# A change to a kernel

A Trainium2 kernel in Tile. Each change is traced through the code before it is run; then its result is given, and at the end why.

## The inputs

From the reference program:

~~~python
D_MODEL = 1024
BATCH = 1
SEQ = 256
DEPTH = 2
DEC_BATCH = 1
DEC_SEQ = 64
PAST_LEN = 256
CHUNK = 64
HEAD_DIM = 64
A_HEADS = D_MODEL // (2 * HEAD_DIM)
B_HEADS = D_MODEL // (2 * HEAD_DIM)
A_WIDTH = A_HEADS * HEAD_DIM
B_WIDTH = B_HEADS * HEAD_DIM
MIX_WIDTH = A_WIDTH + B_WIDTH
A_PAST_CHUNKS = 8
A_PAST = A_PAST_CHUNKS * CHUNK
A_BAND = A_PAST + CHUNK
REL_CLIP = 128
N_REL = 2 * REL_CLIP + 1
IDX_HEADS = 8
IDX_DIM = 64
TOPK_MAX = 256
Q_BLOCK = CHUNK
ROPE_THETA = 10000.0
D_FF = 4 * D_MODEL
LN_EPS = 1e-5
DN_ALPHA = (2 * DEPTH) ** 0.25
DN_BETA = (8 * DEPTH) ** -0.25
IN_SIZES = (A_WIDTH, A_WIDTH, A_WIDTH, B_WIDTH, B_WIDTH, B_WIDTH, IDX_HEADS * IDX_DIM, IDX_DIM, IDX_HEADS)
IN_WIDTH = 3 * A_WIDTH + 3 * B_WIDTH + IDX_HEADS * IDX_DIM + IDX_DIM + IDX_HEADS
kernel_name = 'hybrid_chunkband_dsa_streaming_encoder_step'
_drawn_inputs = setup_inputs
def setup_inputs(seed: int = 0) -> dict:
    key = jax.random.key(seed)
    ks = jax.random.split(key, 20)
    f32 = jnp.float32
    a_keep = min(A_PAST, PAST_LEN)
    x_prompt = jax.random.normal(ks[0], (BATCH, SEQ, D_MODEL), f32)
    x_sample = jax.random.normal(ks[1], (DEC_BATCH, DEC_SEQ, D_MODEL), f32)
    cache_a_k = jax.random.normal(ks[2], (DEPTH, DEC_BATCH, a_keep, A_HEADS, HEAD_DIM), f32)
    cache_a_v = jax.random.normal(ks[3], (DEPTH, DEC_BATCH, a_keep, A_HEADS, HEAD_DIM), f32) * DN_BETA
    cache_b_k = jax.random.normal(ks[4], (DEPTH, DEC_BATCH, PAST_LEN, B_HEADS, HEAD_DIM), f32)
    cache_b_v = jax.random.normal(ks[5], (DEPTH, DEC_BATCH, PAST_LEN, B_HEADS, HEAD_DIM), f32) * DN_BETA
    cache_b_kidx = jax.random.normal(ks[6], (DEPTH, DEC_BATCH, PAST_LEN, IDX_DIM), f32)
    v_a0 = 2 * A_WIDTH
    v_b0 = 3 * A_WIDTH + 2 * B_WIDTH
    col_scale = jnp.ones((IN_WIDTH,), f32).at[v_a0:v_a0 + A_WIDTH].set(DN_BETA).at[v_b0:v_b0 + B_WIDTH].set(DN_BETA)
    w_in = jax.random.normal(ks[7], (DEPTH, D_MODEL, IN_WIDTH), f32) * D_MODEL ** -0.5 * col_scale
    rel_bias = jax.random.normal(ks[8], (DEPTH, A_HEADS, N_REL), f32) * 0.5
    w_out = jax.random.normal(ks[9], (DEPTH, MIX_WIDTH, D_MODEL), f32) * MIX_WIDTH ** -0.5 * DN_BETA
    ln1_g = 1.0 + 0.05 * jax.random.normal(ks[10], (DEPTH, D_MODEL), f32)
    ln1_b = 0.02 * jax.random.normal(ks[11], (DEPTH, D_MODEL), f32)
    w_up = jax.random.normal(ks[12], (DEPTH, D_MODEL, D_FF), f32) * D_MODEL ** -0.5 * DN_BETA
    w_down = jax.random.normal(ks[13], (DEPTH, D_FF, D_MODEL), f32) * D_FF ** -0.5 * DN_BETA
    ln2_g = 1.0 + 0.05 * jax.random.normal(ks[14], (DEPTH, D_MODEL), f32)
    ln2_b = 0.02 * jax.random.normal(ks[15], (DEPTH, D_MODEL), f32)
    return {'x_prompt': x_prompt, 'x_sample': x_sample,
            'cache_a_k': cache_a_k, 'cache_a_v': cache_a_v,
            'cache_b_k': cache_b_k, 'cache_b_v': cache_b_v, 'cache_b_kidx': cache_b_kidx,
            'w_in': w_in, 'rel_bias': rel_bias, 'w_out': w_out,
            'ln1_g': ln1_g, 'ln1_b': ln1_b, 'w_up': w_up, 'w_down': w_down,
            'ln2_g': ln2_g, 'ln2_b': ln2_b}
def setup_inputs(seed=0):
    import zlib
    import numpy as np
    out = dict(_drawn_inputs(seed))
    spreads = {}
    factors = {'cache_a_k': 4.623, 'cache_a_v': 3.633, 'rel_bias': 4.458}
    for name, (base, spread) in spreads.items():
        noise = np.random.default_rng([zlib.crc32(name.encode()), seed]).standard_normal(out[name].shape)
        drawn = base * np.exp(spread * noise) if base else spread * noise
        out[name] = __import__('jax').numpy.asarray(drawn.astype(out[name].dtype))
    for name, factor in factors.items():
        out[name] = (out[name] * factor).astype(out[name].dtype)
    return out
~~~

## The kernel

This version passes the check below.

~~~python
from contextlib import ExitStack
from functools import partial
import numpy as np
import concourse.bass as bass
import concourse.tile as tile
from concourse import mybir
from concourse._compat import with_exitstack
from concourse.masks import make_identity
F32 = mybir.dt.float32
F32R = mybir.dt.float32r
AF = mybir.ActivationFunctionType
ALU = mybir.AluOpType
P = 128
DEPTH = 2
D = 1024
KD = D // P
TP = 256
TS = 64
T = TP + TS
TX = T + 2
HD = 64
NPAIR = 4
NKEY = 320
PAST = 256
DFF = 4096
NF = DFF // P
ALPHA = (2 * DEPTH) ** 0.25
EPS = 1e-5
WI_SCALE = float(np.float32((8 * 64) ** -0.5))
NEG = -1.0e30
TAKEN = -3.0e38
BARRED = -1.0e38
N_UNIT = 67
N_FIRST = 3
FIRST_W = 72 + 2 * P
N_DIST = 447
AHEAD = 4
N_DEFER = 7
N_OUTER = 2
N_SIDE = 4
N_WARM = 6
N_TAIL = 4
STORE = 10.0
TOKENS = slice(0, P), slice(P, 2 * P), slice(T - P, T)
WAIT = [{"lo": 3.4, "rope": 4.6, "scores": 3.4, "peaks": 0.0, "exps": 1.0, "normalise": 5.6, "turn": 3.0,
         "output": 2.0, "finish": 4.0, "value": 5.2, "keys": 6.0, "dots": 10.8, "clip": 0.0, "weigh": 0.2,
         "pick": 4.0, "a": 5.8, "measure": 6.6, "hidden": 4.4, "na": 3, "nb": 1, "pa": 0, "pb": 1, "turn_a": 8.2,
         "apply": 2.6, "renew": 6.2, "renew2": 1.2},
        {"lo": 3.4, "rope": 6.6, "scores": 5.6, "peaks": 0.0, "exps": 2.6, "normalise": 4.2, "turn": 25.8,
         "output": 3.8, "finish": 3.2, "value": 9.2, "keys": 3.0, "dots": 2.8, "clip": 0.0, "weigh": 2.8,
         "pick": 2.2, "a": 0.0, "measure": 3.2, "hidden": 4.0, "na": 2, "nb": 0, "pa": 0, "pb": 0, "turn_a": 5.0,
         "apply": 2.2, "renew": 8.6, "renew2": 1.2}]
IN_NAMES = ["ki0 qi0 qi3 qi2 qi1 qa0 qa1 va2 ka0 va1 ka1 va3 va0 ka3 qa3 ka2 qa2 qb0 kb0 qb3 kb3 qb1 kb1 kb2 qb2 "
            "vb2 vb3 vb1 vb0",
            "va1 va3 va2 va0 qa1 ka1 ka0 qa0 ki0 qi2 qi1 qi0 kb3 qi3 kb1 qa2 ka2 ka3 qa3 kb0 qb2 kb2 qb1 qb0 qb3 "
            "vb1 vb2 vb3 vb0"]
W_IN_ORDER = [[(n[:2], int(n[2])) for n in names.split()] for names in IN_NAMES]
W_IN_AT = {"qa": 0, "ka": 512, "va": 1024, "qb": 1536, "kb": 2048, "vb": 2560, "qi": 3072}
KI_AT = 3584
N_IN = len(W_IN_ORDER[0])
LAYER_UNITS = N_IN + 8 + 32 + 32
OUT_K_ORDER = list(range(8))
NEXT = 3 * 0.136
TURNED = np.concatenate([np.arange(h + 16 * b, h + 16 * b + 16) for b in range(2) for h in (0, HD // 2)])
PARTNER = [p ^ 16 for p in range(32)]
HALVES = [(h, slice(64 * h, 64 * h + 64)) for h in range(2)]
@with_exitstack
def encoder_step(ctx: ExitStack, tc: tile.TileContext, a: dict):
    nc = tc.nc
    ctx.enter_context(tc.manual_schedule())
    const = ctx.enter_context(tc.tile_pool(name="const", bufs=1))
    sb = ctx.enter_context(tc.tile_pool(name="sb", bufs=1))
    ps = ctx.enter_context(tc.tile_pool(name="ps", bufs=1, space=bass.MemoryType.PSUM))
    def ct(shape, name, dt=F32):
        return const.tile(shape, dt, name=name, tag=name)
    uid = [0]
    def st(shape, tag, bufs, dt=F32):
        uid[0] += 1
        return sb.tile(shape, dt, name=f"{tag}_{uid[0]}", tag=tag, bufs=bufs)
    def acc(tag, bufs):
        uid[0] += 1
        return ps.tile([P, 512], F32, name=f"{tag}_{uid[0]}", tag=tag, bufs=bufs)
    def main_acc():
        return acc("mm", 8 - N_SIDE)
    held = [0]
    def side_banks(n, fn, *args):
        if held[0] + n > N_SIDE:
            later(NEXT, fn, *args)
            return None
        held[0] += n
        return [acc("at", N_SIDE) for _ in range(n)]
    def release(n):
        held[0] -= n
    def unit(dt=F32, w=T):
        return st([P, 3 * P], "u", N_UNIT, dt)[:, :w]
    def temp(tag, bufs):
        return st([P, T], tag, bufs)
    clock = [0.0]
    agenda = []
    def later(dt, fn, *args):
        agenda.append((clock[0] + dt, len(agenda), fn, args))
    def advance(dt):
        clock[0] += dt
        while agenda:
            i = min(range(len(agenda)), key=lambda i: agenda[i][0])
            if agenda[i][0] > clock[0]:
                break
            _, _, fn, args = agenda.pop(i)
            fn(*args)
    def put(out, t):
        later(STORE, nc.sync.dma_start, out, t)
    def flush():
        while agenda:
            advance(NEXT)
    units = []
    for i in range(DEPTH):
        at_ki = W_IN_ORDER[i].index(("ki", 0))
        units += [(i, None if s == at_ki else s - (s > at_ki)) for s in range(LAYER_UNITS)]
    raw = {}
    split = {}
    at = {"raw": 0, "split": 0}
    def load_raw(i):
        l, c = units[i]
        if c is None:
            t = st([P, 2, KD, P], "raw", 3)
            nc.sync.dma_start(t[:, 0, :, :72], a["w_ki"][l])
            raw[i] = t[:, 0, :, :72]
        elif c % 2 == 0:
            t = st([P, 2, KD, P], "raw", 3)
            if i == N_FIRST:
                for n in range(2):
                    nc.sync.dma_start(t[:, n], a["w_all"][l, c // 2, :, n])
            else:
                nc.sync.dma_start(t, a["w_all"][l, c // 2])
            raw[i] = t[:, 0]
            raw[i + 1] = t[:, 1]
    def need_raw(upto):
        while at["raw"] <= min(upto, len(units) - 1):
            load_raw(at["raw"])
            at["raw"] += 1
    def prefetch(upto):
        while at["split"] <= min(upto, len(units) - 1):
            i = at["split"]
            while i not in raw:
                advance(NEXT)
            w = raw.pop(i)
            n = w.shape[2]
            hi = st([P, KD, P], "wh", 5, F32R)[:, :, :n]
            lo = st([P, KD, P], "wl", 5, F32R)[:, :, :n]
            nc.scalar.activation(hi, w, AF.Copy)
            split[i] = (hi, lo)
            at["split"] += 1
            later(WAIT[l]["lo"], split_rest, i, hi, lo, w)
    def split_rest(i, hi, lo, w):
        nc.vector.tensor_tensor(lo, w, hi.bitcast(F32), op=ALU.subtract)
        whole.add(i)
        if units[i][1] is None or units[i][1] % 2:
            need_raw(i + 3)
    def until(ready):
        while not ready():
            advance(NEXT)
    def mm3(out, i, k, xh, xl, first, last):
        until(lambda: i in whole)
        hi, lo = split[i]
        nc.tensor.matmul(out, hi[:, k], xh, start=first, stop=False)
        nc.tensor.matmul(out, hi[:, k], xl, start=False, stop=False)
        nc.tensor.matmul(out, lo[:, k], xh, start=False, stop=last)
        advance(NEXT)
    x = ct([P, KD, T], "x")
    ident = ct([P, P], "ident")
    mean_w = ct([P, P], "mean_w")
    eps = ct([P, 1], "eps")
    rope = ct([P, 4, T], "rope")
    ln = ct([P, DEPTH, 4, KD], "ln")
    nc.gpsimd.memset(mean_w, -1.0 / D)
    xs = [(unit(F32R), unit(F32R)) for _ in range(KD)]
    fw = [unit(w=FIRST_W) for _ in range(KD)]
    fh, fl = st([P, KD, FIRST_W], "rh", 1, F32R), st([P, KD, FIRST_W], "rl", 1, F32R)
    for i, (c0, c1) in enumerate(((0, 72), (72, 72 + P), (72 + P, FIRST_W))):
        split[i] = fh[:, :, c0:c1], fl[:, :, c0:c1]
    at["raw"], at["split"] = N_FIRST, N_FIRST
    whole = set(range(N_FIRST))
    cuts = [slice(0, 1), slice(1, 2)] + [slice(k, k + 2) for k in range(2, KD, 2)]
    for k in range(2):
        nc.scalar.dma_start(fw[k], a["w_first"][:, k])
    for g in cuts:
        nc.sync.dma_start(x[:, g], a["xT"][:, g])
        for k in range(max(g.start, 2), g.stop):
            nc.sync.dma_start(fw[k], a["w_first"][:, k])
    need_raw(3)
    nc.sync.dma_start(rope, a["rope"])
    need_raw(5)
    nc.sync.dma_start(ln, a["ln"])
    make_identity(nc, ident)
    nc.gpsimd.memset(eps, EPS)
    warm = main_acc()
    for _ in range(N_WARM):
        nc.tensor.matmul(warm[:, :P], mean_w, mean_w, start=True, stop=True)
    for k in range(KD):
        nc.scalar.activation(xs[k][0], x[:, k], AF.Copy)
        if k == 0:
            nc.vector.tensor_copy(fh[:, k], fw[k])
        else:
            nc.scalar.activation(fh[:, k], fw[k], AF.Copy)
        nc.vector.tensor_tensor(xs[k][1], x[:, k], xs[k][0].bitcast(F32), op=ALU.subtract)
        nc.vector.tensor_tensor(fl[:, k], fw[k], fh[:, k].bitcast(F32), op=ALU.subtract)
    fresh = set(range(KD))
    rh, rl = [st([P, KD, FIRST_W], t, 1, F32R)[:, :, :TX] for t in ("rh", "rl")]
    stats = []
    def project(i, defer, *uses):
        prefetch(i + len(uses) - 1 + AHEAD)
        accs = []
        for n in range(len(uses)):
            accs.append(main_acc()[:split[i + n][0].shape[2]])
        for k in range(KD):
            until(lambda: k in (norm.ready if defer else fresh))
            if i == 0:
                for part, of in ((0, 0), (0, 1), (1, 0)):
                    for n, p in enumerate(accs):
                        nc.tensor.matmul(p[:, :T], split[n][part][:, k], xs[k][of], start=k == 0 and part + of == 0,
                                         stop=k == KD - 1 and part == 1)
                advance(N_FIRST * NEXT)
                continue
            for n, p in enumerate(accs):
                if defer:
                    mm3(p[:, :TX], i + n, k, rh[:, k], rl[:, k], k == 0, k == KD - 1)
                else:
                    mm3(p[:, :T], i + n, k, *xs[k], k == 0, k == KD - 1)
        def settle(p, use):
            if not stats:
                later(NEXT, settle, p, use)
                return
            n = p.shape[0]
            mu, rstd = stats
            c, u = st([P, 1], "c", 6)[:n], temp("z", 3)[:n]
            nc.vector.scalar_tensor_tensor(u, mu[:n], p[:, T:T + 1], p[:, :T], op0=ALU.mult, op1=ALU.add)
            nc.vector.tensor_copy(c, p[:, T + 1:TX])
            nc.vector.tensor_tensor(u, u, rstd[:n], op=ALU.mult)
            later(NEXT, use, (u, c))
        for p, use in zip(accs, uses):
            if defer:
                settle(p, use)
            else:
                use((p[:, :T], None))
    def evacuate(dst, src, scale=1.0):
        s, b = src
        if b is None:
            nc.scalar.activation(dst, s, AF.Copy, scale=scale)
        elif scale != 1.0:
            nc.vector.tensor_scalar(dst, s, b, scale, op0=ALU.add, op1=ALU.mult)
        else:
            nc.scalar.activation(dst, s, AF.Identity, bias=b, scale=scale)
    def rotate(t, f, c):
        sw = unit()
        nc.vector.stream_shuffle(sw, f, PARTNER)
        nc.vector.tensor_tensor(t, f, rope[:, c], op=ALU.mult)
        nc.vector.tensor_tensor(sw, sw, rope[:, c + 1], op=ALU.mult)
        nc.vector.tensor_tensor(t, t, sw, op=ALU.add)
    def roped(t, src, c, out, then):
        f = unit()
        evacuate(f, src)
        def turn():
            rotate(t, f, c)
            if out is not None:
                put(out, t)
            then()
        later(WAIT[l]["rope"], turn)
    def value(v, src, out, then):
        f = unit()
        evacuate(f, src)
        put(out, f)
        def turn():
            got = side_banks(1, turn)
            if not got:
                return
            pt = got[0]
            release(1)
            for c, n in ((0, P), (1, P), (2, TS)):
                nc.tensor.transpose(pt[:n, c * P:(c + 1) * P], f[:, c * P:c * P + n], ident)
            nc.scalar.activation(v[:, 0:2], pt[:, 0:2 * P].rearrange("p (c d) -> p c d", c=2), AF.Copy)
            nc.scalar.activation(v[:TS, 2], pt[:TS, 2 * P:3 * P], AF.Copy)
            then()
        later(WAIT[l]["value"], turn)
    def bias_tiles(l, j):
        e = a["rel"]
        bp, bs = [unit(w=3 * P) for _ in range(2)], unit()
        for h in range(2):
            off = e.offset + (l * 8 + 2 * j + h) * N_DIST
            for dst, at0, n, m in ((bp[h][:, 0:P], 192, P, P), (bp[h][:, P:], 64, P, 2 * P),
                                   (bs[64 * h:64 * h + 64], 0, TS, NKEY)):
                nc.gpsimd.dma_start(dst, bass.AP(tensor=e.tensor, offset=off + at0, ap=[[1, n], [1, m]]))
        return bp, bs
    def sample_blocks(f, at, keep):
        other = f[:, (at + 64 if keep == 0 else at - 64):][:, :64]
        here = f[:, at:at + 64]
        mine, rest = HALVES[keep][1], HALVES[1 - keep][1]
        nc.gpsimd.tensor_copy(other[rest], here[rest])
        nc.gpsimd.memset(here[rest], 0.0)
        nc.gpsimd.memset(other[mine], 0.0)
    class Pair:
        def __init__(self, l, br, j, add):
            self.qf, self.k, self.v = unit(w=3 * P), unit(), unit(w=3 * P).rearrange("p (c d) -> p c d", c=3)
            self.o = unit(F32R), unit(F32R)
            self.flip = br == "a"
            self.q = self.qf[:, 64:] if self.flip else self.qf[:, :T]
            self.qs = self.qf[:, :P] if self.flip else self.qf[:, 2 * P:]
            nc.gpsimd.memset(self.v[TS:, 2], 0.0)
            self.add = add
            self.kc, self.vc = unit(w=PAST), unit(w=PAST).rearrange("p (c d) -> p c d", c=2)
            nc.gpsimd.dma_start(self.kc, a["kc" + br][l, j])
            nc.gpsimd.dma_start(self.vc, a["vc" + br][l, j])
            self.cols = (slice(192, T), slice(64, 192), slice(0, 64)) if self.flip else (
                slice(0, P), slice(P, 2 * P), slice(TP, T))
            self.have = set()
            self.done = False
        def got(self, what):
            self.have.add(what)
            if what == "q":
                sample_blocks(self.qf, 64 if self.flip else 2 * P, 1 if self.flip else 0)
            if what in "qk" and {"q", "k"} <= self.have:
                later(WAIT[l]["scores"], self.scores)
            if {"v", "p"} <= self.have:
                later(WAIT[l]["output"], self.output)
        def scores(self):
            if not self.add:
                later(NEXT, self.scores)
                return
            q, k = self.q, self.k
            t0, t1, ts = self.cols
            banks = side_banks(3, self.scores)
            if not banks:
                return
            for t, c0, c1 in ((t0, 0, P), (t1, P, 3 * P)):
                for h, r in HALVES:
                    nc.tensor.matmul(banks[h][:, c0:c1], q[r, t], k[r, 0:c1 - c0], start=True, stop=True)
            for keys, c0, c1 in ((self.kc, 0, PAST), (k[:, TP:T], PAST, NKEY)):
                nc.tensor.matmul(banks[2][:, c0:c1], self.qs, keys, start=True, stop=True)
            if self.flip:
                for b in self.add[0]:
                    nc.gpsimd.memset(b[64:P, 64:P], NEG)
                    nc.gpsimd.memset(b[64:P, 5 * 64:6 * 64], NEG)
            later(WAIT[l]["peaks"], self.peaks, banks)
        def peaks(self, banks):
            add_p, add_s = self.add
            self.sp = [unit(w=3 * P) for _ in range(2)]
            self.ss = unit()
            self.mx, self.sums = st([P, 5], "mx", 3), st([P, 5], "sums", 3)
            self.parts = []
            for h in range(2):
                for c0, c1 in ((0, P), (P, 3 * P)):
                    self.parts.append((self.sp[h][:, c0:c1], banks[h][:, c0:c1], add_p[h][:, c0:c1]))
            self.parts.append((self.ss, banks[2][:, :NKEY], add_s))
            for i, (dst, s, add) in enumerate(self.parts):
                nc.vector.tensor_tensor_reduce(dst, s, add, scale=1.0, scalar=-3.0e38, op0=ALU.add, op1=ALU.max,
                                               accum_out=self.mx[:, i:i + 1])
            release(3)
            nc.vector.tensor_scalar(self.mx, self.mx, -1.0, None, op0=ALU.mult)
            later(WAIT[l]["exps"], self.exps)
        def exps(self):
            for i, (p, _, _) in enumerate(self.parts):
                nc.scalar.activation(p, p, AF.Exp, bias=self.mx[:, i:i + 1], scale=1.0,
                                     accum_out=self.sums[:, i:i + 1])
            later(WAIT[l]["normalise"], self.normalise)
        def normalise(self):
            nc.vector.reciprocal(self.sums, self.sums)
            for i, (p, _, _) in enumerate(self.parts):
                if i < WAIT[l]["na" if self.flip else "nb"]:
                    nc.scalar.activation(p, p, AF.Copy, scale=self.sums[:, i:i + 1])
                else:
                    nc.vector.tensor_scalar(p, p, self.sums[:, i:i + 1], None, op0=ALU.mult)
            later(WAIT[l]["turn_a" if self.flip else "turn"], self.turn)
        def turn(self):
            banks = side_banks(3, self.turn)
            if not banks:
                return
            release(3)
            self.pt = []
            for h, (p, t) in enumerate(zip((*self.sp, self.ss), banks)):
                pt = unit(w=3 * P)
                if h == 2:
                    nc.gpsimd.memset(pt[TS:, 2 * P:], 0.0)
                for c, n in ((0, P), (1, P), (2, P if h < 2 else TS)):
                    nc.tensor.transpose(t[:n, c * P:(c + 1) * P], p[:, c * P:c * P + n], ident)
                if h < WAIT[l]["pa" if self.flip else "pb"]:
                    nc.vector.tensor_copy(pt, t[:, :3 * P])
                elif h < 2:
                    nc.scalar.activation(pt, t[:, :3 * P], AF.Copy)
                else:
                    nc.scalar.activation(pt[:, :2 * P], t[:, :2 * P], AF.Copy)
                    nc.scalar.activation(pt[:TS, 2 * P:], t[:TS, 2 * P:3 * P], AF.Copy)
                self.pt.append(pt)
            self.got("p")
        def output(self):
            t0, t1, ts = self.cols
            got = side_banks(1, self.output)
            if not got:
                return
            v, vc, pt, p = self.v, self.vc, self.pt, got[0]
            for t, c, n, first, last in ((t0, 0, 0, True, True), (t1, 0, 1, True, False), (t1, 1, 2, False, True)):
                for h, r in HALVES:
                    nc.tensor.matmul(p[r, t], v[:, c, r], pt[h][:, n * P:(n + 1) * P], start=first, stop=last)
            for c, vals in enumerate((vc[:, 0], vc[:, 1], v[:, 2])):
                for h, r in HALVES:
                    nc.tensor.matmul(p[r, ts], vals[:, r], pt[2][:, c * P + 64 * h:c * P + 64 * h + 64],
                                     start=c == 0, stop=c == 2)
            later(WAIT[l]["finish"], self.finish, p)
        def finish(self, p):
            pv = p[:, T - 1::-1] if self.flip else p[:, :T]
            nc.scalar.activation(self.o[0], pv, AF.Copy)
            nc.vector.tensor_tensor(self.o[1], pv, self.o[0].bitcast(F32), op=ALU.subtract)
            release(1)
            self.done = True
    class Index:
        def __init__(self, l):
            self.l = l
            self.qf = [unit(w=3 * P) for _ in range(4)]
            self.q = [q[:, :T] for q in self.qf]
            self.kx = unit(w=PAST)
            nc.gpsimd.dma_start(self.kx, a["kidx"][l])
            self.mask = []
            self.k = self.w = None
            self.weighed = 0
        def keys(self, src):
            self.kw, self.kd = unit(), unit()
            evacuate(self.kw[:72], src)
            for h in range(2):
                nc.scalar.activation(self.kd[64 * h:64 * h + 64], self.kw[0:64], AF.Copy)
            later(WAIT[l]["keys"], self.turn)
        def turn(self):
            self.k = unit()
            rotate(self.k, self.kd, 0)
            put(a["o_ki"][self.l], self.k[0:64])
            self.weights()
        def weights(self):
            got = side_banks(1, self.weights)
            if not got:
                return
            release(1)
            kw, pw = self.kw, got[0]
            i8 = ident[64:72, 64:72]
            for c in range(2):
                nc.tensor.matmul(pw[:, 8 * c:8 * c + 8], kw[64:72, c * P:(c + 1) * P], i8, start=True, stop=True)
            for h, r in HALVES:
                nc.tensor.matmul(pw[r, 16:20], kw[64:72, TP:T], i8[:, h::2], start=True, stop=True)
            self.w = st([P, 20], "wi", 1)
            nc.vector.tensor_scalar(self.w, pw[:, 0:20], WI_SCALE, None, op0=ALU.mult)
            self.sp, self.ss = unit(w=3 * P), unit()
            self.cuts = ((self.sp, 0, P), (self.sp, P, 3 * P), (self.ss, 0, NKEY))
        def got(self, j):
            sample_blocks(self.qf[j], 2 * P, 0)
            later(WAIT[l]["dots"], self.dots, j)
        def dots(self, j):
            if self.k is None:
                later(NEXT, self.dots, j)
                return
            q, k = self.q[j], self.k
            banks = side_banks(3, self.dots, j)
            if not banks:
                return
            for c0, c1, t in ((0, P, slice(0, P)), (P, 3 * P, slice(P, 2 * P))):
                for h, r in HALVES:
                    nc.tensor.matmul(banks[h][:, c0:c1], q[r, t], k[r, 0:c1 - c0], start=True, stop=True)
            for keys, c0, c1 in ((self.kx, 0, PAST), (k[:, TP:T], PAST, NKEY)):
                nc.tensor.matmul(banks[2][:, c0:c1], self.qf[j][:, 2 * P:], keys, start=True, stop=True)
            later(WAIT[l]["clip"], self.clip, j, banks)
        def clip(self, j, banks):
            parts = [unit(w=3 * P), unit(w=3 * P), unit()]
            for r, p in zip(parts, banks):
                nc.scalar.activation(r, p[:, :r.shape[1]], AF.Relu)
            release(3)
            later(WAIT[l]["weigh"], self.weigh, j, parts)
        def weigh(self, j, parts):
            if self.w is None:
                later(NEXT, self.weigh, j, parts)
                return
            for h in range(2):
                for i in range(3 if h == 0 else 2):
                    sc, c0, c1 = self.cuts[i]
                    n = 8 * i + (j if i == 2 else 2 * j + h)
                    w, r = self.w[:, n:n + 1], parts[2 if i == 2 else h][:, c0:c1]
                    if self.weighed == 0 and h == 0:
                        nc.vector.tensor_scalar(sc[:, c0:c1], r, w, None, op0=ALU.mult)
                    else:
                        nc.vector.scalar_tensor_tensor(sc[:, c0:c1], r, w, sc[:, c0:c1], op0=ALU.mult, op1=ALU.add)
            self.weighed += 1
            if self.weighed == 4:
                nc.vector.memset(self.sp[0:64, 64:P], BARRED)
                nc.vector.memset(self.sp[0:64, 5 * 64:6 * 64], BARRED)
                other = unit()
                for h, r in HALVES:
                    nc.scalar.activation(other[r], self.ss[64 - 64 * h:128 - 64 * h], AF.Copy)
                later(NEXT, self.fold, other)
        def fold(self, other):
            nc.vector.tensor_tensor(self.ss, self.ss, other, op=ALU.add)
            self.pick(0)
        def pick(self, n):
            now = [c for c, rounds in zip(self.cuts, (8, 8, 10)) if n < rounds]
            tops = [st([P, 8], "m8", 4) for _ in now]
            for m8, (sc, c0, c1) in zip(tops, now):
                nc.vector.max(m8, sc[:, c0:c1])
            for m8, (sc, c0, c1) in zip(tops, now):
                nc.vector.match_replace(out=sc[:, c0:c1], in_to_replace=m8, in_values=sc[:, c0:c1], imm_value=TAKEN)
            if n < 9:
                later(WAIT[l]["pick"], self.pick, n + 1)
                return
            for sc in (self.sp, self.ss):
                nc.vector.tensor_scalar(sc, sc, -2.0e38, NEG, op0=ALU.is_gt, op1=ALU.mult)
            self.mask += [(self.sp, self.sp), self.ss]
    class Norm:
        def __init__(self, l, which, ahead):
            self.g, self.b = ln[:, l, 2 * which], ln[:, l, 2 * which + 1]
            self.ahead = ahead
            self.s1, self.s2 = temp("s1", 1), temp("s2", 1)
            self.left = KD
            self.ready = set()
            self.done = set()
            if ahead:
                gb = ln[:, l, 2 * which:2 * which + 2].rearrange("p a k -> p k a")
                nc.scalar.activation(rh[:, :, T:TX], gb, AF.Copy)
                nc.vector.tensor_tensor(rl[:, :, T:TX], gb, rh[:, :, T:TX].bitcast(F32), op=ALU.subtract)
        def add(self, m, psum):
            r = x[:, m]
            nc.vector.scalar_tensor_tensor(r, r, ALPHA, psum, op0=ALU.mult, op1=ALU.add)
            if self.ahead:
                nc.scalar.activation(rh[:, m, :T], r, AF.Copy, scale=self.g[:, m:m + 1])
            sq = self.s2 if self.left == KD and m == 0 else temp("sq", 2)
            nc.scalar.activation(sq, r, AF.Square)
            later(NEXT, self.sum, m, sq)
        def sum(self, m, sq):
            r = x[:, m]
            if self.ahead:
                nc.vector.scalar_tensor_tensor(rl[:, m, :T], r, self.g[:, m:m + 1], rh[:, m, :T].bitcast(F32),
                                               op0=ALU.mult, op1=ALU.subtract)
            self.ready.add(m)
            if self.left == KD:
                nc.vector.tensor_copy(self.s1, r)
            else:
                nc.vector.tensor_tensor(self.s1, self.s1, r, op=ALU.add)
                nc.vector.tensor_tensor(self.s2, self.s2, sq, op=ALU.add)
            self.left -= 1
            if self.ahead and not self.left:
                later(WAIT[l]["measure"], self.measure)
        def measure(self):
            got = side_banks(2, self.measure)
            if not got:
                return
            release(2)
            pm, pe = got
            nc.tensor.matmul(pm[:, :T], mean_w, self.s1, start=True, stop=True)
            nc.tensor.matmul(pe[:, :T], mean_w, self.s2, start=True, stop=True)
            self.mu, self.rstd = temp("mu", 1), temp("rstd", 1)
            nc.scalar.activation(self.rstd, pm[:, :T], AF.Square)
            nc.scalar.activation(self.mu, pm[:, :T], AF.Copy)
            nc.vector.tensor_tensor(self.rstd, pe[:, :T], self.rstd, op=ALU.add)
            nc.scalar.activation(self.rstd, self.rstd, AF.Sqrt, bias=eps, scale=-1.0)
            nc.vector.reciprocal(self.rstd, self.rstd)
            stats[:] = [self.mu, self.rstd]
        def apply(self, k, to=None):
            r = x[:, k:k + 2]
            for s, op in ((self.mu, ALU.add), (self.rstd, ALU.mult)):
                nc.vector.tensor_tensor(r, r, s[:, None].to_broadcast([P, 2, T]), op=op)
            later(WAIT[l]["apply"], self.scale, k, to)
        def scale(self, k0, to):
            for k in (k0, k0 + 1):
                g, b = self.g[:, k:k + 1], self.b[:, k:k + 1]
                nc.scalar.activation(x[:, k], x[:, k], AF.Identity, bias=b, scale=g)
                self.done.add(k)
            if to is not None:
                for k in (k0, k0 + 1):
                    nc.scalar.activation(to[k][0], x[:, k], AF.Copy)
                later(WAIT[l]["apply"], self.rest, k0, to)
        def rest(self, k0, to):
            for k in (k0, k0 + 1):
                nc.vector.tensor_tensor(to[k][1], x[:, k], to[k][0].bitcast(F32), op=ALU.subtract)
                fresh.add(k)
    class LastNorm(Norm):
        def __init__(self, l, which):
            super().__init__(l, which, False)
            self.rg = st([P, KD, FIRST_W], "rh", 1)[:, :, :T]
            self.g_row = st([P, KD, FIRST_W], "rl", 1)[0:1, 0:4].rearrange("p k t -> p (k t)")[:, :D]
            nc.sync.dma_start(self.g_row, a["g_last"])
            self.ones = unit(w=P)
            nc.gpsimd.memset(self.ones, 1.0)
        def add(self, m, psum):
            if m < KD - 1:
                super().add(m, psum)
            else:
                self.finish(psum)
        def sum(self, m, sq):
            super().sum(m, sq)
            nc.scalar.activation(self.rg[:, m], x[:, m], AF.Copy, scale=self.g[:, m:m + 1])
        def finish(self, psum):
            m, g, b, rg = KD - 1, self.g, self.b, self.rg
            r, sq = x[:, m], temp("sq", 2)
            on_pe = range(N_TAIL)
            pc, pm, pr = side_banks(3, None)
            banks = {}
            def centre(k, part):
                if part == 0:
                    banks[k] = main_acc()[:, :T]
                    nc.tensor.matmul(banks[k], ident, rg[:, k], start=True, stop=False)
                else:
                    nc.tensor.matmul(banks[k], self.g_row[:, k * P:(k + 1) * P], mu, start=False, stop=True)
            def gather(c0, part, first=False, last=False):
                for i, t in enumerate(TOKENS):
                    nc.tensor.matmul(pc[:, c0 + i:c0 + i + 1], part[:, t], mean_w[:, 0:1], start=first and i == 0,
                                     stop=last and i == 2)
            gather(3, self.s2, first=True)
            centre(0, 0)
            nc.vector.scalar_tensor_tensor(r, r, ALPHA, psum, op0=ALU.mult, op1=ALU.add)
            nc.scalar.activation(sq, r, AF.Square)
            nc.vector.tensor_tensor(self.s1, self.s1, r, op=ALU.add)
            gather(0, self.s1)
            gather(3, sq, last=True)
            nc.tensor.matmul(pm[:, :T], mean_w, self.s1, start=True, stop=True)
            mu, w, v = temp("mu", 1)[0:1], st([P, 3], "mx", 3), st([P, 3], "sums", 3)
            nc.scalar.activation(w, pc[:, 0:3], AF.Square)
            nc.scalar.activation(rg[:, m], r, AF.Copy, scale=g[:, m:m + 1])
            nc.vector.tensor_tensor(v, pc[:, 3:6], w, op=ALU.add)
            nc.scalar.activation(v, v, AF.Sqrt, bias=eps, scale=-1.0)
            nc.scalar.activation(mu, pm[0:1, :T], AF.Copy)
            off_pe = [k for k in range(KD) if k not in on_pe]
            def take_mean(k):
                nc.vector.scalar_tensor_tensor(rg[:, k], pm[:, :T], g[:, k:k + 1], rg[:, k], op0=ALU.mult, op1=ALU.add)
            nc.vector.reciprocal(v, v)
            d = temp("rstd", 1)
            nc.vector.tensor_tensor(d[:, :2 * P].rearrange("p (c d) -> p c d", c=2),
                                    ident[:, None].to_broadcast([P, 2, P]),
                                    v[:, 0:2, None].to_broadcast([P, 2, P]), op=ALU.mult)
            nc.scalar.activation(d[:, 2 * P:T], ident[:, 64:P], AF.Copy, scale=v[:, 2:3])
            for k in off_pe:
                take_mean(k)
            centre(1, 0)
            nc.tensor.matmul(pr[:, :T], self.ones, d, start=True, stop=True)
            centre(0, 1)
            centre(1, 1)
            for k in on_pe[2:]:
                centre(k, 0)
                centre(k, 1)
            rstd = temp("sq", 2)
            nc.scalar.activation(rstd, pr[:, :T], AF.Copy)
            for k in off_pe + list(on_pe):
                pair = (banks[k], rstd) if k in banks else (rg[:, k], pr[:, :T])
                nc.vector.tensor_tensor(x[:, k], *pair, op=ALU.mult)
                nc.scalar.activation(x[:, k], x[:, k], AF.Identity, bias=b[:, k:k + 1])
                nc.sync.dma_start(a["o_y"][:, k], x[:, k])
            release(3)
    norm = None
    for l in range(DEPTH):
        base = l * LAYER_UNITS
        index = Index(l)
        pairs = {}
        def take(name, j, src):
            if name == "ki":
                index.keys(src)
            elif name == "qi":
                roped(index.q[j], src, 0, None, lambda: index.got(j))
            else:
                p, kind, br = pairs[name[1], j], name[0], name[1]
                if kind == "v":
                    value(p.v, src, a["o_" + name][l, j], lambda: p.got("v"))
                elif br == "b":
                    roped(getattr(p, kind), src, 2 if kind == "q" else 0, a["o_kb"][l, j] if kind == "k" else None,
                          lambda: p.got(kind))
                elif kind == "q":
                    evacuate(p.q, (src[0][:, T - 1::-1], src[1]), scale=HD ** -0.5)
                    later(WAIT[l]["a"] - WAIT[l]["scores"] if kind == "k" else 0, p.got, kind)
                else:
                    evacuate(p.k, src)
                    put(a["o_ka"][l, j], p.k)
                    later(WAIT[l]["a"] - WAIT[l]["scores"] if kind == "k" else 0, p.got, kind)
        uses = []
        for s, (name, j) in enumerate(W_IN_ORDER[l]):
            br = name[1]
            if name[1] in "ab" and (br, j) not in pairs:
                pairs[br, j] = Pair(l, br, j, bias_tiles(l, j) if br == "a" else index.mask)
            uses.append(partial(take, name, j))
            if l > 0 or s > N_FIRST - 2:
                project(base + s + 1 - len(uses), l > 0 and s < N_DEFER, *uses)
                uses = []
        wo = base + N_IN
        stats.clear()
        norm = Norm(l, 0, True)
        prefetch(wo + AHEAD)
        accs = [main_acc() for _ in range(N_OUTER)]
        order = [pairs["ab"[k // 4], k % 4] for k in OUT_K_ORDER]
        for i, k in enumerate(OUT_K_ORDER):
            until(lambda: order[i].done)
            for m in range(N_OUTER):
                mm3(accs[m][:, :T], wo + m, k, *order[i].o, i == 0, i == KD - 1)
        for m in range(KD):
            if m < N_OUTER:
                p = accs[m]
            else:
                prefetch(wo + m + AHEAD)
                p = main_acc()
                for i, k in enumerate(OUT_K_ORDER):
                    mm3(p[:, :T], wo + m, k, *order[i].o, i == 0, i == KD - 1)
            norm.add(m, p[:, :T])
        hid = {}
        def hidden(f, src):
            u, b = src
            hh, hl = unit(F32R), unit(F32R)
            nc.scalar.activation(u, u, AF.Relu, bias=b)
            nc.scalar.activation(hh, u, AF.Square)
            later(WAIT[l]["hidden"], hidden_rest, f, u, hh, hl)
        def hidden_rest(f, u, hh, hl):
            h = temp("h", 2)
            nc.vector.tensor_tensor(h, u, u, op=ALU.mult)
            nc.vector.tensor_tensor(hl, h, hh.bitcast(F32), op=ALU.subtract)
            hid[f] = hh, hl
        project(wo + KD, True, partial(hidden, 0), partial(hidden, 1))
        for f in range(2, NF):
            project(wo + KD + f, True, partial(hidden, f))
        wd = wo + KD + NF
        final = l == DEPTH - 1
        before = norm
        for m in range(KD):
            if m % 2 == 0:
                later(2.0, before.apply, m)
            p = main_acc()
            for c in range(4):
                prefetch(wd + 4 * m + c + AHEAD)
                for k in range(KD):
                    until(lambda: KD * c + k in hid)
                    mm3(p[:, :T], wd + 4 * m + c, k, *hid[KD * c + k], c + k == 0, c == 3 and k == KD - 1)
            if m == 0:
                norm = LastNorm(l, 1) if final else Norm(l, 1, True)
                stats.clear()
            until(lambda: m in before.done)
            norm.add(m, p[:, :T])
        if not final:
            fresh.clear()
            xs = [(unit(F32R), unit(F32R)) for _ in range(KD)]
            def renew(k, norm=norm, to=xs):
                if stats:
                    norm.apply(k, to)
                else:
                    later(NEXT, renew, k)
            for k in range(0, KD, 2):
                later(WAIT[l]["renew"] + WAIT[l]["renew2"] * k, renew, k)
    flush()
def rope_tables():
    half = HD // 2
    inv = np.float32(10000.0) ** (-np.arange(half, dtype=np.float32) / np.float32(half))
    ang = np.arange(T, dtype=np.float32)[None, :] * inv.astype(np.float32)[:, None]
    c, s = np.cos(ang).astype(np.float32), np.sin(ang).astype(np.float32)
    cos = np.concatenate([c, c, c, c], 0)
    sin = np.concatenate([-s, s, -s, s], 0)
    scale = np.float32(HD ** -0.5)
    rows = np.concatenate([TURNED, HD + TURNED])
    return np.ascontiguousarray(np.stack([cos, sin, cos * scale, sin * scale], 1)[rows])
def lay_out(i):
    c = np.ascontiguousarray
    xt = np.concatenate([i["x_prompt"][0], i["x_sample"][0]], 0)
    out = {"xT": c(xt.T.reshape(KD, P, T).transpose(1, 0, 2)), "rope": rope_tables()}
    w = i["w_in"].reshape(DEPTH, KD, P, -1)
    order = np.arange(w.shape[-1])
    for at, n in ((W_IN_AT["qb"], 8), (W_IN_AT["kb"], 8), (W_IN_AT["qi"], 8), (KI_AT, 1)):
        order[at:at + n * HD] = (at + HD * np.arange(n)[:, None] + TURNED).ravel()
    w = w[..., order]
    out["w_ki"] = c(w[:, :, :, KI_AT:KI_AT + 72].transpose(0, 2, 1, 3))
    def blocks(w, starts):
        b = np.stack([w[:, :, :, s:s + P] for s in starts], 1)
        return b.transpose(0, 1, 3, 2, 4)
    starts = [[W_IN_AT[n] + P * j for n, j in order if n != "ki"] for order in W_IN_ORDER]
    parts = [np.concatenate([blocks(w[l:l + 1], starts[l]) for l in range(DEPTH)])]
    parts.append(blocks(i["w_out"].reshape(DEPTH, KD, P, D), range(0, D, P)))
    parts.append(blocks(i["w_up"].reshape(DEPTH, KD, P, DFF), range(0, DFF, P)))
    wd = i["w_down"].reshape(DEPTH, 4, KD, P, KD, P).transpose(0, 4, 1, 3, 2, 5)
    parts.append(wd.reshape(DEPTH, 32, P, KD, P))
    wa = np.concatenate(parts, 1)
    out["w_all"] = c(wa.reshape(DEPTH, 50, 2, P, KD, P).transpose(0, 1, 3, 2, 4, 5))
    out["w_first"] = c(np.concatenate([out["w_ki"][0], out["w_all"][0, 0, :, 0], out["w_all"][0, 0, :, 1]], 2))
    for br in "ab":
        k = i[f"cache_{br}_k"][:, 0]
        if br == "b":
            k = k[..., TURNED]
        out["kc" + br] = c(k.reshape(DEPTH, PAST, NPAIR, P).transpose(0, 2, 3, 1))
        v = i[f"cache_{br}_v"][:, 0]
        out["vc" + br] = c(v.reshape(DEPTH, 2, P, NPAIR, P).transpose(0, 3, 2, 1, 4))
    ki = i["cache_b_kidx"][:, 0][..., TURNED].transpose(0, 2, 1)
    out["kidx"] = c(np.concatenate([ki, ki], 1))
    r = i["rel_bias"]
    out["rel"] = c(np.concatenate([np.repeat(r[:, :, 256:], N_DIST - 256, 2), r[:, :, :0:-1]], 2))
    lns = np.stack([i["ln1_g"], i["ln1_b"], i["ln2_g"], i["ln2_b"]], 1)
    out["g_last"] = c(i["ln2_g"][DEPTH - 1:])
    out["ln"] = c(lns.reshape(DEPTH, 4, KD, P).transpose(3, 0, 1, 2))
    return out
_OUTS = {
    "o_y": (P, KD, T),
    "o_ka": (DEPTH, NPAIR, P, T), "o_va": (DEPTH, NPAIR, P, T),
    "o_kb": (DEPTH, NPAIR, P, T), "o_vb": (DEPTH, NPAIR, P, T),
    "o_ki": (DEPTH, HD, T),
}
def kernel(**inputs):
    import concourse.bacc as bacc
    from concourse.bass_utils import run_bass_kernel_spmd
    arrays = lay_out({k: np.asarray(v) for k, v in inputs.items()})
    nc = bacc.Bacc("TRN2", target_bir_lowering=False, num_devices=1, dynamic_dma_scratch_size=4096)
    aps = {}
    for name, v in arrays.items():
        aps[name] = nc.dram_tensor(name, v.shape, mybir.dt.from_np(v.dtype), kind="ExternalInput").ap()
    for name, shape in _OUTS.items():
        aps[name] = nc.dram_tensor(name, shape, F32, kind="ExternalOutput").ap()
    with tile.TileContext(nc) as tc:
        encoder_step(tc, aps)
    r = run_bass_kernel_spmd(nc, [arrays], core_ids=[0]).results[0]
    c = np.ascontiguousarray
    y = np.asarray(r["o_y"]).transpose(1, 0, 2).reshape(D, T).T
    out = [c(y[None, :TP]), c(y[None, TP:])]
    heads = {}
    for n in ("ka", "va", "kb", "vb"):
        heads[n] = np.asarray(r["o_" + n]).reshape(DEPTH, 8, HD, T).transpose(0, 3, 1, 2)[:, None]
    heads["ki"] = np.asarray(r["o_ki"]).transpose(0, 2, 1)[:, None]
    back = np.argsort(TURNED)
    for n in ("kb", "ki"):
        heads[n] = heads[n][..., back]
    order = ("ka", "va", "kb", "vb", "ki")
    return tuple(out + [c(heads[n][:, :, :TP]) for n in order] + [c(heads[n][:, :, TP:]) for n in order])
~~~

## The check

Each version is built for the chip and then run in the instruction-level simulator with its race detector on. The run must end, and the outputs must be finite and agree with the reference within bounds. A version can fail by a data race, a semaphore race, a deadlock, NaN or inf, wrong values, a read of memory that it has not written, or a refusal by the build. The simulator fills memory that was never written with NaN and refuses most reads of bytes that still belong to an earlier tile. Tile gives a tile its slot at its first write; tiles of one tag take their slots in the order in which the code first writes them, while other ready work may be reordered; a deadlock over slots is found when the kernel is built.

## Change 1, to the kernel above

~~~diff
--- before.py
+++ after.py
@@ -39,7 +39,8 @@
 N_OUTER = 2
 N_SIDE = 4
 N_WARM = 6
-N_TAIL = 4
+N_TAIL = 2
+BY_POOL = 3, 5, 7
 STORE = 10.0
 TOKENS = slice(0, P), slice(P, 2 * P), slice(T - P, T)
 WAIT = [{"lo": 3.4, "rope": 4.6, "scores": 3.4, "peaks": 0.0, "exps": 1.0, "normalise": 5.6, "turn": 3.0,
@@ -579,8 +580,6 @@
             self.rg = st([P, KD, FIRST_W], "rh", 1)[:, :, :T]
             self.g_row = st([P, KD, FIRST_W], "rl", 1)[0:1, 0:4].rearrange("p k t -> p (k t)")[:, :D]
             nc.sync.dma_start(self.g_row, a["g_last"])
-            self.ones = unit(w=P)
-            nc.gpsimd.memset(self.ones, 1.0)
         def add(self, m, psum):
             if m < KD - 1:
                 super().add(m, psum)
@@ -614,34 +613,32 @@
             gather(3, sq, last=True)
             nc.tensor.matmul(pm[:, :T], mean_w, self.s1, start=True, stop=True)
             mu, w, v = temp("mu", 1)[0:1], st([P, 3], "mx", 3), st([P, 3], "sums", 3)
-            nc.scalar.activation(w, pc[:, 0:3], AF.Square)
             nc.scalar.activation(rg[:, m], r, AF.Copy, scale=g[:, m:m + 1])
-            nc.vector.tensor_tensor(v, pc[:, 3:6], w, op=ALU.add)
-            nc.scalar.activation(v, v, AF.Sqrt, bias=eps, scale=-1.0)
+            nc.vector.tensor_tensor(w, pc[:, 0:3], pc[:, 0:3], op=ALU.mult)
+            nc.vector.tensor_tensor(v, w, pc[:, 3:6], op=ALU.add)
+            nc.vector.tensor_scalar(v, v, -1.0, EPS, op0=ALU.mult, op1=ALU.add)
+            nc.vector.tensor_scalar(v, v, -0.5, None, op0=ALU.pow)
             nc.scalar.activation(mu, pm[0:1, :T], AF.Copy)
             off_pe = [k for k in range(KD) if k not in on_pe]
-            def take_mean(k):
+            for i, t in enumerate(TOKENS):
+                lo = 64 if i == 2 else 0
+                nc.tensor.matmul(pr[:, t.start + lo:t.stop], v[:, i:i + 1].to_broadcast([P, P]), ident[:, lo:],
+                                 start=i == 0, stop=i == 2)
+            rstd = temp("sq", 2)
+            nc.scalar.activation(rstd, pr[:, :T], AF.Copy)
+            for k in off_pe:
                 nc.vector.scalar_tensor_tensor(rg[:, k], pm[:, :T], g[:, k:k + 1], rg[:, k], op0=ALU.mult, op1=ALU.add)
-            nc.vector.reciprocal(v, v)
-            d = temp("rstd", 1)
-            nc.vector.tensor_tensor(d[:, :2 * P].rearrange("p (c d) -> p c d", c=2),
-                                    ident[:, None].to_broadcast([P, 2, P]),
-                                    v[:, 0:2, None].to_broadcast([P, 2, P]), op=ALU.mult)
-            nc.scalar.activation(d[:, 2 * P:T], ident[:, 64:P], AF.Copy, scale=v[:, 2:3])
-            for k in off_pe:
-                take_mean(k)
             centre(1, 0)
-            nc.tensor.matmul(pr[:, :T], self.ones, d, start=True, stop=True)
             centre(0, 1)
             centre(1, 1)
             for k in on_pe[2:]:
                 centre(k, 0)
                 centre(k, 1)
-            rstd = temp("sq", 2)
-            nc.scalar.activation(rstd, pr[:, :T], AF.Copy)
             for k in off_pe + list(on_pe):
-                pair = (banks[k], rstd) if k in banks else (rg[:, k], pr[:, :T])
-                nc.vector.tensor_tensor(x[:, k], *pair, op=ALU.mult)
+                if k in banks:
+                    nc.vector.tensor_tensor(x[:, k], banks[k], rstd, op=ALU.mult)
+                else:
+                    (nc.gpsimd if k in BY_POOL else nc.vector).tensor_tensor(x[:, k], rg[:, k], rstd, op=ALU.mult)
                 nc.scalar.activation(x[:, k], x[:, k], AF.Identity, bias=b[:, k:k + 1])
                 nc.sync.dma_start(a["o_y"][:, k], x[:, k])
             release(3)
~~~

### Trace

1. The hunks, in order.
   - `N_TAIL = 2` leaves only k = 0, 1 on TensorE. `BY_POOL = 3, 5, 7` is a new name.
   - `LastNorm.__init__` loses the `ones` unit tile and its memset.
   - In `finish`, the mean square moves from ScalarE to VectorE and reads `pc` through `tensor_tensor`. The root becomes a multiply-add followed by `ALU.pow`.
   - `d` and its matmul with `ones` are replaced by three matmuls into `pr`, whose stationary operand is a broadcast column of `v`.
   - The `rstd` copy moves up, and the mean is taken out of six blocks instead of four.
   - The final multiply by `rstd` runs on GpSimd for k = 3, 5, 7.

2. Are the blocks still split completely? `on_pe = range(2)`, so `off_pe` is 2..7. `centre(0, 0)`, `centre(1, 0)`, `centre(0, 1)` and `centre(1, 1)` fill banks 0 and 1, and `on_pe[2:]` is empty. The final loop visits 2, 3, 4, 5, 6, 7, 0, 1, so every block is written and stored once. The main pool has 8 − 4 = 4 banks; the live needs are `psum` for m = 7 and two centre banks. Demand falls.

3. Removal of `ones`: its only reader was `matmul(pr[:, :T], self.ones, d, ...)`, which is also removed. The `u` tag has one tile less, which loosens its rotation. `d` was the only use of `temp("rstd", 1)` in `finish`; without it, no wait is owed there by any remaining reader.

4. The new matmuls into `pr`, by hand.
   - i = 0: columns 0..128, stationary `v[:, 0:1]` broadcast to [128, 128], moving `ident[:, 0:]`. Each output is the sum over p of v[p, 0]·ident[p, n], which is v[n, 0] on all partitions.
   - i = 1: columns 128..256, with v[n, 1].
   - i = 2: `TOKENS[2]` is 192..320 and `lo` is 64, so columns 256..320 take `ident[:, 64:]`, 64 wide, giving v[64 + n, 2]. In `gather`, partition q of column 2 is token 192 + q, so 64 + n is token 256 + n.
   All 320 columns are written exactly once.

5. Does a single `start` suffice for three column ranges? The Trainium skill's PSUM page states that the first matmul's flag clears the written bits of the whole 2 KiB bank over the quadrants it writes, and that a later matmul without it overwrites where the bit is clear. The first output covers all four quadrants. Columns 128..320 therefore overwrite and hold no stale sum. The step-0 stationary is an ordinary element step along the partition, with dim 0 still stepping partitions.

6. Buffers for `rstd`: `temp("sq", 2)` is requested twice in `finish`, for `sq` and then `rstd`, as before. The moved copy waits for the `pr` matmuls, which wait for `v` on VectorE. Before `rstd`, ScalarE issues the square of r, the copy into `rg[:, 7]`, and `mu`; none of those needs `rstd`. TensorE then reaches `centre(0, 1)`, which needs `mu`, already queued on ScalarE ahead of `rstd`. No cycle forms.

7. GpSimd operands: `x[:, k]`, `rg[:, k]` and `rstd` are all SBUF. The old second operand `pr` would have been illegal there, but `rstd` is its SBUF copy. VectorE writes `rg[:, k]` in the mean step and ScalarE reads `x[:, k]` afterwards; both are tile accesses that get their semaphores from dependency tracking. This closes.

8. Signs of the variance: `mean_w` holds −1/D, so `pc[:, 0:3]` is −mean and `pc[:, 3:6]` is −E[r²]. With w = mean², v = mean² − E[r²] = −var; times −1 plus EPS is var + eps, and power −0.5 gives the reciprocal root. The algebra matches the old Sqrt and reciprocal, if w is right. EPS is an fp32 immediate.

9. Is w computed by a legal instruction? The line is `nc.vector.tensor_tensor(w, pc[:, 0:3], pc[:, 0:3], op=ALU.mult)`. `pc` comes from `side_banks`, so from pool `ps` in PSUM, and both tensor inputs are PSUM tensors. The PSUM page of the Trainium skill allows a VectorE instruction at most one tensor input from PSUM; given two, trn2 reads the second as zeros without reporting an error. The listed exceptions are pointer scalars and the match-value pairs; this is neither.

10. Do the neighbouring lines do the same? `v = w + pc[:, 3:6]` has one PSUM tensor. `settle` reads `mu[:n]` as a tensor, `p[:, T:T + 1]` as a pointer scalar and `p[:, :T]` as a tensor, so one counts. The mean step reads `pm` with SBUF `rg`. The final multiply pairs `banks[k]` with SBUF `rstd`. The removed square was a one-input ScalarE activation, which did not meet this rule. The new line is the only violation.

11. What follows from it? If the builder enforces the operand rule, the kernel is refused before any value exists. If the rule is modelled as zeros, w = 0 and rstd uses E[r²] instead of the variance, a small relative shift of about mean²/2var in `o_y`. If both reads are honoured, the result is right. Which of the three holds is not printed.

12. Weighing: the matmuls, buffers, engine order and algebra close. The one fault is the double PSUM read in the square, present on every schedule and met first at build time. The forecast is a refusal of that operand pair, with wrong values the next possibility and a pass if neither the builder nor the simulator applies the rule.

Verdict before the run: the build refuses it (chance of passing: 36 in 100).

### Result

The version was refused by the build.

~~~text
AssertionError: tensor_tensor: in0 and in1 cannot both be in PSUM; an instruction reads at most one non-scalar input from PSUM (copy one to SBUF first)
  line 804, in kernel: encoder_step(tc, aps)
  line 728, in encoder_step: norm.add(m, p[:, :T])
  line 587, in add: self.finish(psum)
  line 617, in finish: nc.vector.tensor_tensor(w, pc[:, 0:3], pc[:, 0:3], op=ALU.mult)
~~~

## Trying a fix

Step 9 found this fault: the refusal at line 617 names `in0` and `in1` of the square, both `pc[:, 0:3]`. Moving it off ScalarE set it off. A repair can supply one factor from SBUF; `w` can hold that copy, keeping the square on VectorE.

~~~diff
--- before.py
+++ after.py
@@ -615,5 +615,6 @@
             mu, w, v = temp("mu", 1)[0:1], st([P, 3], "mx", 3), st([P, 3], "sums", 3)
             nc.scalar.activation(rg[:, m], r, AF.Copy, scale=g[:, m:m + 1])
-            nc.vector.tensor_tensor(w, pc[:, 0:3], pc[:, 0:3], op=ALU.mult)
+            nc.vector.tensor_copy(w, pc[:, 0:3])
+            nc.vector.tensor_tensor(w, w, pc[:, 0:3], op=ALU.mult)
             nc.vector.tensor_tensor(v, w, pc[:, 3:6], op=ALU.add)
             nc.vector.tensor_scalar(v, v, -1.0, EPS, op0=ALU.mult, op1=ALU.add)
~~~

The multiply now reads `w` in SBUF and `pc` in PSUM, so one tensor input comes from PSUM. Writing `w` in place over equal elements is the pattern `self.s1` already uses, and no tile is added. The risk lies in lines the refusal hid: `ALU.pow` on VectorE, the zero-step stationary operand `v[:, i:i + 1].to_broadcast([P, P])`, and the GpSimd multiplies. Their operands and columns check out by hand, so a pass is likelier. Chance of passing: 82 in 100.

The patched version was refused by the build.

~~~text
DOES NOT COMPILE: (TensorScalarPtr: I-9443)Source Kernel "kernel:"File "kernel.py",line 621 [INTERNAL_ERROR] [NCC_IXCG864] ISA check failed
 6# 0x0000563299F2059B in bin/walrus_driver
[cut]
~~~

### A second try, on top of the first

The first fault is gone; a second, which it hid, now shows. The first message put the square at line 617. The patch added one line there, so the square is at 618, the sum into `v` at 619, the multiply-add at 620 and `nc.vector.tensor_scalar(v, v, -0.5, None, op0=ALU.pow)` at 621, the line of NCC_IXCG864. The message names TensorScalarPtr and no field, and its tail is cut. Printed lines already use `tensor_scalar` with one scalar and `None`, so the likely cause is `ALU.pow` on VectorE, which change 1 brought in; no other printed line uses it. A repair can supply the reciprocal root through operations the passing kernel used: ScalarE's Sqrt, then VectorE's `reciprocal`. The multiply-add already yields var + EPS, so Sqrt needs neither `bias=eps` nor `scale=-1.0`.

~~~diff
--- before.py
+++ after.py
@@ -619,5 +619,6 @@
             nc.vector.tensor_tensor(v, w, pc[:, 3:6], op=ALU.add)
             nc.vector.tensor_scalar(v, v, -1.0, EPS, op0=ALU.mult, op1=ALU.add)
-            nc.vector.tensor_scalar(v, v, -0.5, None, op0=ALU.pow)
+            nc.scalar.activation(v, v, AF.Sqrt)
+            nc.vector.reciprocal(v, v)
             nc.scalar.activation(mu, pm[0:1, :T], AF.Copy)
             off_pe = [k for k in range(KD) if k not in on_pe]
~~~

Both replacements ran on `v` in the passing version, and `v` holds var + EPS before them, so it ends as the reciprocal root. ScalarE issues Sqrt before `mu` and the `rstd` copy, and it waits only on VectorE lines already issued, so no cycle forms. No slot is added. What remains untested is the zero-step stationary operand of the `pr` matmuls and the GpSimd multiplies, which the build may still refuse; a pass is likelier. Chance of passing: 82 in 100.

The patched version passed the check.

The run confirms that both refusals are gone; the patched version was not run on a chip. The two patches together cure both faults. Square and multiply-add stay on VectorE, and the `pr` matmuls and GpSimd multiplies stay too. The second patch gives up the one-instruction root: `Sqrt` returns to ScalarE, between VectorE's multiply-add and `reciprocal`. Which field of the pow instruction failed the ISA check is not shown.

## Why change 1 failed

Two lines of the change were refused, one after the other. For the square, the builder and the Trainium skill's PSUM page set the same limit: a VectorE instruction takes at most one non-scalar input from PSUM. Two slices of one tile count as two inputs. Before the change the square was a ScalarE `activation`, with one PSUM input.

The second refusal came from the compiler back end's code generation, after the builder had accepted the kernel. Its rule is that each instruction must pass the ISA check in the form in which it is emitted; that the builder accepts an operation does not settle this. VectorE's `tensor_scalar` with `ALU.pow` as `op0`, -0.5 and no second operation did not pass; replacing that line alone turned the refusal into a pass. Before the change, ScalarE's `Sqrt` and VectorE's `reciprocal` formed the root, so no `ALU.pow` was emitted.

On a chip. The build refuses this version, so no program exists and nothing reaches a chip.

The trace in hindsight. The forecast was right about the first refusal. Step 9 decided it by tracing both operands to `side_banks`; step 10 correctly set apart the neighbours that read one PSUM tensor.

The "step-0 stationary" of step 5 is the operand `v[:, i:i + 1].to_broadcast([P, P])` of the three matmuls in step 4, whose stride along the free dimension is 0; the build accepted it in the patched version.

Step 11 left open whether the builder enforces the rule; the result settles that it does. Step 12's "The one fault is the double PSUM read" is false: the `ALU.pow` line was refused next. Step 8 checked its algebra, and no step asked whether that instruction could be emitted. For the same reason the right result that step 11 expects if both reads are honoured, and the wrong values and the pass that step 12 keeps open, were not possible: with the square accepted, the back end still refuses the `ALU.pow` line.

To carry over. When elementwise work moves from ScalarE to VectorE, trace both tensor inputs to their pools, since two from PSUM are refused even when they are the same slice; and treat an operation in a form that no passing line uses as unproven, however right its algebra.
